# A change to a kernel

A Trainium2 kernel in Tile. Each change is traced through the code before it is run; then its result is given, and at the end why.

## The inputs

From the reference program:

~~~python
D_MODEL = 2048
BATCH = 1
SEQ = 256
DEPTH = 1
SB_HEADS = 8
SB_HEAD_DIM = 128
SB_WIDTH = SB_HEADS * SB_HEAD_DIM
SB_BLOCK = 128
SSD_D_INNER = 2048
SSD_HEAD_DIM = 64
SSD_HEADS = SSD_D_INNER // SSD_HEAD_DIM
SSD_GROUPS = 8
SSD_HEADS_PER_GROUP = SSD_HEADS // SSD_GROUPS
SSD_STATE = 128
SSD_CONV = 4
SSD_CHUNK = 256
SSD_CONV_CH = SSD_D_INNER + 2 * SSD_GROUPS * SSD_STATE
MEM_LEN = 256
MEM_HEADS = 4
MEM_HEAD_DIM = 256
MEM_WIDTH = MEM_HEADS * MEM_HEAD_DIM
N_BRANCHES = 3
NORM_EPS = 1e-6
IN_SPLITS = (SB_WIDTH, SB_WIDTH, SB_WIDTH, SB_WIDTH,
             SSD_D_INNER, SSD_CONV_CH, SSD_HEADS,
             MEM_WIDTH, MEM_WIDTH,
             N_BRANCHES * D_MODEL)
IN_WIDTH = sum(IN_SPLITS)
kernel_name = 'hybrid_stickbreak_ssd_memory_gated'
_drawn_inputs = setup_inputs
def setup_inputs(seed: int = 0) -> dict:
    key = jax.random.key(seed)
    ks = jax.random.split(key, 20)
    def dense(k, fan_in, fan_out):
        return jax.random.normal(k, (DEPTH, fan_in, fan_out), jnp.float32) * fan_in ** -0.5
    def gain(k, dim):
        return 1.0 + 0.02 * jax.random.normal(k, (DEPTH, dim), jnp.float32)
    dt0 = jnp.exp(jax.random.uniform(ks[8], (DEPTH, SSD_HEADS), jnp.float32,
                                     float(np.log(1e-3)), float(np.log(1e-1))))
    dt_bias = dt0 + jnp.log(-jnp.expm1(-dt0))
    a_log = jnp.log(jax.random.uniform(ks[9], (DEPTH, SSD_HEADS), jnp.float32, 1.0, 16.0))
    return {
        'x': jax.random.normal(ks[0], (BATCH, SEQ, D_MODEL), jnp.float32),
        'mem': jax.random.normal(ks[1], (BATCH, MEM_LEN, D_MODEL), jnp.float32),
        'norm_w': gain(ks[2], D_MODEL),
        'mem_norm_w': gain(ks[3], D_MODEL),
        'w_in': dense(ks[4], D_MODEL, IN_WIDTH),
        'b_gate': 0.01 * jax.random.normal(ks[5], (DEPTH, N_BRANCHES * D_MODEL), jnp.float32),
        'conv_w': jax.random.normal(ks[6], (DEPTH, SSD_CONV, SSD_CONV_CH), jnp.float32) * SSD_CONV ** -0.5,
        'conv_b': 0.01 * jax.random.normal(ks[7], (DEPTH, SSD_CONV_CH), jnp.float32),
        'dt_bias': dt_bias,
        'a_log': a_log,
        'd_skip': 1.0 + 0.1 * jax.random.normal(ks[10], (DEPTH, SSD_HEADS), jnp.float32),
        'ssd_norm_w': gain(ks[11], SSD_D_INNER),
        'w_mem_kv': dense(ks[12], D_MODEL, 2 * MEM_WIDTH),
        'w_branch_sb': dense(ks[13], SB_WIDTH, D_MODEL),
        'w_branch_ssd': dense(ks[14], SSD_D_INNER, D_MODEL),
        'w_branch_mem': dense(ks[15], MEM_WIDTH, D_MODEL),
        'w_out': dense(ks[16], D_MODEL, D_MODEL),
        'final_norm_w': 1.0 + 0.02 * jax.random.normal(ks[17], (D_MODEL,), jnp.float32),
    }
def setup_inputs(seed=0):
    import zlib
    import numpy as np
    out = dict(_drawn_inputs(seed))
    spreads = {}
    factors = {'norm_w': 3.555,
     'mem_norm_w': 8.0,
     'b_gate': 26.698,
     'conv_b': 58.076,
     'ssd_norm_w': 48.512,
     'final_norm_w': 8.01,
     'd_skip': 8.0}
    for name, (base, spread) in spreads.items():
        noise = np.random.default_rng([zlib.crc32(name.encode()), seed]).standard_normal(out[name].shape)
        drawn = base * np.exp(spread * noise) if base else spread * noise
        out[name] = __import__('jax').numpy.asarray(drawn.astype(out[name].dtype))
    for name, factor in factors.items():
        out[name] = (out[name] * factor).astype(out[name].dtype)
    return out
~~~

## The kernel

This version passes the check below.

~~~python
import math
from collections import deque
from contextlib import ExitStack
import concourse.bass as bass
import concourse.tile as tile
from concourse import mybir
from concourse.masks import make_identity
from concourse._compat import with_exitstack
F32 = mybir.dt.float32
F32R = mybir.dt.float32r
AF = mybir.ActivationFunctionType
ALU = mybir.AluOpType
AX = mybir.AxisListType
P = 128
D = 2048
T = 256
NKT = D // P
GW = 512
KC = 2
EPS = 1e-6
RAWB = 4
WARM = 8
NEG = -1.0e30
SB_HEADS = 8
MEM_HEADS = 4
SSD_GROUPS = 8
SSD_HEADS = 32
C_SBQ, C_SBK, C_SBV, C_SBZ = 0, 1024, 2048, 3072
C_SSDZ, C_XBC, C_DT = 4096, 6144, 10240
C_MEMQ, C_MEMZ, C_GATE = 10272, 11296, 12320
@with_exitstack
def trunk_kernel(
    ctx: ExitStack,
    tc: tile.TileContext,
    x, mem, norm_w, mem_norm_w, w_in, b_gate, conv_w, conv_b, dt_bias, a_log,
    d_skip, ssd_norm_w, w_mem_kv, w_branch_sb, w_branch_ssd, w_branch_mem,
    w_out, final_norm_w, out,
):
    nc = tc.nc
    const = ctx.enter_context(tc.tile_pool(name="const", bufs=1))
    big = ctx.enter_context(tc.tile_pool(name="big", bufs=16))
    stage = ctx.enter_context(tc.tile_pool(name="stage", bufs=3))
    tmp = ctx.enter_context(tc.tile_pool(name="tmp", bufs=2))
    sm = ctx.enter_context(tc.tile_pool(name="sm", bufs=4))
    dram = ctx.enter_context(tc.tile_pool(name="dram", bufs=1, space=bass.MemoryType.DRAM))
    psA = ctx.enter_context(tc.tile_pool(name="psA", bufs=4, space=bass.MemoryType.PSUM))
    psB = ctx.enter_context(tc.tile_pool(name="psB", bufs=4, space=bass.MemoryType.PSUM))
    cnt = [0]
    def nm(s):
        cnt[0] += 1
        return f"{s}_{cnt[0]}"
    def slot(shape, dt=F32, n="slot"):
        return big.tile(shape, dt, tag="slot", name=nm(n))
    def t4(shape, n="t4"):
        return tmp.tile(shape, F32, tag="t4", name=nm(n), bufs=3)
    def ta(shape, n):
        return tmp.tile(shape, F32, tag="ta", name=nm(n), bufs=3)
    def tb(shape, n, dt=F32):
        return tmp.tile(shape, dt, tag="tb", name=nm(n), bufs=4)
    def tq(shape, n):
        return tmp.tile(shape, F32, tag="tq", name=nm(n), bufs=2)
    def small(shape, n="small"):
        return sm.tile(shape, F32, tag="small", name=nm(n), bufs=12)
    def bank(shape, n="bank"):
        return psB.tile(shape, F32, tag="bank", name=nm(n))
    pinned = [True]
    def pin(ins):
        return tc.keep_in_program_order(ins) if pinned[0] else ins
    memw = const.tile([P, 16], F32, name="memw")
    vecs = const.tile([P, 64], F32, name="vecs")
    convw = const.tile([P, 4, 32], F32, name="convw")
    normw, ssdw, convb = vecs[:, 0:16], vecs[:, 16:32], vecs[:, 32:64]
    vrows_m = tb([16, P], "vrows_m")
    nc.scalar.dma_start(vrows_m, mem_norm_w.rearrange("(r c) -> r c", c=P))
    ones = const.tile([P, P], F32, name="ones")
    nc.gpsimd.memset(ones, 1.0)
    ident = const.tile([P, P], F32, name="ident")
    make_identity(nc, ident)
    mhalf = const.tile([P, 2], F32, name="mhalf")
    nc.gpsimd.memset(mhalf, -0.5)
    fold = const.tile([64, 32], F32, name="fold")
    nc.gpsimd.tensor_tensor(fold, ident[0:64, 0:32], ident[0:64, 32:64], ALU.add)
    warm = bank([P, P], "warm")
    for _ in range(WARM):
        nc.tensor.matmul(warm, ones, ones, start=True, stop=True)
    vp = bank([P, 16], "vp")
    pin(nc.tensor.transpose(vp, vrows_m, ident[0:16, 0:16]))
    pin(nc.vector.tensor_copy(memw, vp))
    upper = const.tile([P, P], F32, name="upper")
    nc.gpsimd.affine_select(out=upper, in_=ones, compare_op=ALU.is_gt, fill=0.0,
                            base=0, pattern=[[-1, P]], channel_multiplier=1)
    lower = const.tile([P, P], F32, name="lower")
    nc.gpsimd.affine_select(out=lower, in_=ones, compare_op=ALU.is_ge, fill=0.0,
                            base=0, pattern=[[1, P]], channel_multiplier=-1)
    smask = const.tile([P, 3, P], F32, name="smask")
    nc.gpsimd.memset(smask, 0.0)
    for i in (0, 2):
        nc.gpsimd.affine_select(out=smask[:, i], in_=smask[:, 1], compare_op=ALU.is_gt,
                                fill=NEG, base=0, pattern=[[1, P]], channel_multiplier=-1)
    dmask = const.tile([P, P], F32, name="dmask")
    nc.gpsimd.affine_select(out=dmask, in_=smask[:, 1], compare_op=ALU.is_ge,
                            fill=NEG, base=0, pattern=[[1, P]], channel_multiplier=-1)
    hrow = const.tile([P, 3, SSD_HEADS], F32, name="hrow")
    dtb, arow, drow = hrow[:, 0], hrow[:, 1], hrow[:, 2]
    rs_mem = const.tile([P, 2], F32, name="rs_mem")
    rs_x = const.tile([P, 2], F32, name="rs_x")
    rbc_m = const.tile([P, T], F32, name="rbc_m")
    rbc_x = const.tile([P, T], F32, name="rbc_x")
    dts = const.tile([P, 2, SSD_HEADS], F32, name="dts")
    nac = const.tile([P, 2, SSD_HEADS], F32, name="nac")
    edge = const.tile([P, 2, SSD_HEADS], F32, name="edge")
    def rsqrt_mean(dst, ss, n, k):
        m = small([P, k], "ms")
        nc.gpsimd.tensor_scalar(m, ss, 1.0 / n, EPS, ALU.mult, ALU.add)
        nc.gpsimd.tensor_tensor(dst, m, mhalf[:, 0:k], ALU.pow)
    def split(hi, lo, src, scale=None):
        h32 = hi.bitcast(F32)
        if scale is None:
            pin(nc.scalar.activation(hi, src, AF.Copy))
            pin(nc.vector.tensor_tensor(lo, src, h32, ALU.subtract))
        else:
            pin(nc.scalar.activation(hi, src, AF.Copy, scale=scale))
            pin(nc.vector.scalar_tensor_tensor(lo, src, scale, h32, ALU.mult, ALU.subtract))
    class Cols:
        def __init__(self, nk, n):
            self.hi = [slot([P, 8, T], F32R, n + "h") for _ in range(nk // 8)]
            self.lo = [slot([P, 8, T], F32R, n + "l") for _ in range(nk // 8)]
        def at(self, kt):
            return self.hi[kt // 8][:, kt % 8], self.lo[kt // 8][:, kt % 8]
    lanes = [deque(), deque()]
    post = deque()
    turn = [0]
    def advance(lane):
        while lane:
            try:
                next(lane[0])
                return
            except StopIteration:
                lane.popleft()
    def pump():
        turn[0] += 1
        if post:
            post.popleft()()
        advance(lanes[turn[0] % 2])
    def drain():
        while lanes[0] or lanes[1] or post:
            pump()
    def load_chunk(w, c0, width, k0, kc):
        raw = stage.tile([P, kc, width], F32, tag="raw", name=nm("raw"), bufs=RAWB)
        nc.sync.dma_start(
            raw, w[k0 * P:(k0 + kc) * P, c0:c0 + width].rearrange("(k p) n -> p k n", p=P))
        return raw
    def gemm(lhs, nk, w, c0, evac, cols=False, before=None, pumps=True,
             sizes=None):
        acc = [psA.tile([P, GW], F32, tag="acc", name=nm("acc")) for _ in range(2)]
        k0 = 0
        for kc in sizes or [KC] * (nk // KC):
            raw = load_chunk(w, c0, GW, k0, kc)
            if before is not None:
                before(k0)
            wh = stage.tile([P, kc, GW], F32R, tag="wh", name=nm("wh"))
            wl = stage.tile([P, kc, GW], F32R, tag="wl", name=nm("wl"))
            split(wh, wl, raw)
            for j in range(kc):
                kt = k0 + j
                lh, ll = lhs.at(kt)
                first, last = kt == 0, kt == nk - 1
                if cols:
                    for b in range(4):
                        a = acc[b // 2][:, (b % 2) * T:(b % 2 + 1) * T]
                        bs = slice(b * P, (b + 1) * P)
                        nc.tensor.matmul(a, wh[:, j, bs], lh, start=first and b % 2 == 0,
                                         stop=False, skip_group_check=True)
                        nc.tensor.matmul(a, wh[:, j, bs], ll, start=False, stop=False,
                                         skip_group_check=True)
                        nc.tensor.matmul(a, wl[:, j, bs], lh, start=False, stop=last,
                                         skip_group_check=True)
                    continue
                for t in range(2):
                    a = acc[t]
                    tt = slice(t * P, (t + 1) * P)
                    nc.tensor.matmul(a, lh[:, tt], wh[:, j], start=first, stop=False)
                    nc.tensor.matmul(a, lh[:, tt], wl[:, j], start=False, stop=False)
                    nc.tensor.matmul(a, ll[:, tt], wh[:, j], start=False, stop=last)
            k0 += kc
            if pumps:
                pump()
        if cols:
            acc = [a.rearrange("p (b t) -> p b t", t=T) for a in acc]
        evac(acc)
    def to_cols(dst, b0, scale):
        def evac(acc):
            for pr in range(2):
                nc.vector.tensor_tensor(dst[:, b0 + 2 * pr:b0 + 2 * pr + 2], acc[pr],
                                        scale.unsqueeze(1).to_broadcast([P, 2, T]), ALU.mult)
        return evac
    def spread(dst, rs):
        dg = tq([P, 2, P], "dg")
        ps = bank([P, T], "rbc")
        for t in range(2):
            nc.vector.tensor_scalar(dg[:, t], ident, rs[:, t:t + 1], None, ALU.mult)
            nc.tensor.matmul(ps[:, t * P:(t + 1) * P], ones, dg[:, t], start=True, stop=True)
        nc.vector.tensor_copy(dst, ps)
    def to_split_cols(dst, b0, scale):
        def evac(acc):
            for pr in range(2):
                u = tq([P, 2, T], "u")
                nc.vector.tensor_tensor(u, acc[pr], scale.unsqueeze(1).to_broadcast([P, 2, T]),
                                        ALU.mult)
                bs = slice(b0 + 2 * pr, b0 + 2 * pr + 2)
                split(dst.hi[0][:, bs], dst.lo[0][:, bs], u)
        return evac
    def to_split_rows(hi, lo, c0, scales):
        def evac(acc):
            for t in range(2):
                split(hi[:, t, c0:c0 + GW], lo[:, t, c0:c0 + GW], acc[t],
                      scale=scales[:, t:t + 1])
        return evac
    def to_rows(dst, c0, scales):
        def evac(acc):
            for t in range(2):
                nc.scalar.activation(dst[:, t, c0:c0 + GW], acc[t], AF.Copy,
                                     scale=scales[:, t:t + 1])
        return evac
    def load_rows(src, n):
        rows = [slot([P, D], F32, n) for _ in range(2)]
        def part(c0, c1):
            for t in range(2):
                nc.sync.dma_start(rows[t][:, c0:c1], src[t * P:(t + 1) * P, c0:c1])
        return rows, part
    def rows_to_cols(rows, dst, w, k0):
        ps = bank([P, 2, T], "xt")
        for j in range(2):
            for t in range(2):
                nc.tensor.transpose(ps[:, j, t * P:(t + 1) * P],
                                    rows[t][:, (k0 + j) * P:(k0 + j + 1) * P], ident)
        for j in range(2):
            hi, lo = dst.at(k0 + j)
            split(hi, lo, ps[:, j], scale=w[:, k0 + j:k0 + j + 1])
    def row_squares(rows, ss, q):
        for t in range(2):
            junk = tq([P, 512], "junk")
            pin(nc.scalar.activation(junk, rows[t][:, q * 512:(q + 1) * 512], AF.Square,
                                     accum_out=ss[:, t, q:q + 1]))
    def row_scales(dst, ss):
        s1 = small([P, 2], "s1")
        pin(nc.vector.tensor_reduce(s1, ss, AX.X, ALU.add))
        rsqrt_mean(dst, s1, D, 2)
    memT = Cols(NKT, "memT")
    hT = Cols(NKT, "hT")
    mrows, mload = load_rows(mem, "mrows")
    xrows, xload = load_rows(x, "xrows")
    ss_m = const.tile([P, 2, 4], F32, name="ss_m")
    ss_x = const.tile([P, 2, 4], F32, name="ss_x")
    kT = Cols(8, "kT")
    vh = slot([P, 2, 1024], F32R, "vh")
    vl = slot([P, 2, 1024], F32R, "vl")
    def before0(k0):
        if k0 % 2:
            return
        if k0 == 0:
            mload(2 * P, 4 * P)
            mload(4 * P, 8 * P)
        elif k0 in (2, 4):
            mload((k0 + 2) * 2 * P, (k0 + 4) * 2 * P)
        rows_to_cols(mrows, memT, memw, k0)
        if k0 >= 8:
            row_squares(mrows, ss_m, (k0 - 8) // 2)
        if k0 == 14:
            row_scales(rs_mem, ss_m)
    def x_steps():
        ps = bank([P, P], "cwp")
        vrows_a = tb([P, P], "vrows_a")
        vrows_b = tb([64, P], "vrows_b")
        nc.scalar.dma_start(vrows_b[0:16], norm_w.rearrange("(r c) -> r c", c=P))
        nc.scalar.dma_start(vrows_b[16:32], ssd_norm_w.rearrange("(r c) -> r c", c=P))
        nc.scalar.dma_start(vrows_b[32:64], conv_b.rearrange("(r c) -> r c", c=P))
        nc.scalar.dma_start(vrows_a, conv_w.rearrange("j (r c) -> (j r) c", c=P))
        for i, v in enumerate((dt_bias, a_log, d_skip)):
            nc.scalar.dma_start(hrow[:, i], v.partition_broadcast(P))
        yield
        nc.tensor.transpose(ps, vrows_a, ident)
        nc.vector.tensor_copy(convw.rearrange("p a b -> p (a b)"), ps)
        ps = bank([P, 64], "vecp")
        nc.tensor.transpose(ps, vrows_b, ident[0:64, 0:64])
        nc.vector.tensor_copy(vecs, ps)
        spread(rbc_m, rs_mem)
        yield
        for k0 in range(0, NKT, 2):
            rows_to_cols(xrows, hT, normw, k0)
            if k0 >= 8:
                row_squares(xrows, ss_x, (k0 - 8) // 2)
            yield
        row_scales(rs_x, ss_x)
        spread(rbc_x, rs_x)
    mload(0, 2 * P)
    gemm(memT, NKT, w_mem_kv, 1024, to_split_rows(vh, vl, 0, rs_mem), before=before0,
         pumps=False, sizes=[1, 1] + [2] * 7)
    pinned[0] = False
    for q in range(4):
        xload(q * 512, (q + 1) * 512)
    lanes[0].append(x_steps())
    gemm(memT, NKT, w_mem_kv, 1024 + GW, to_split_rows(vh, vl, GW, rs_mem))
    for g in range(2):
        gemm(memT, NKT, w_mem_kv, g * GW, to_split_cols(kT, 4 * g, rbc_m), cols=True)
    drain()
    wdt = tb([P, NKT, SSD_HEADS], "wdt")
    nc.sync.dma_start(wdt, w_in[:, C_DT:C_DT + SSD_HEADS].rearrange("(k p) n -> p k n", p=P))
    wd2 = tmp.tile([P, NKT, 2, SSD_HEADS], F32R, tag="t4", name=nm("wd2"), bufs=3)
    split(wd2[:, :, 0], wd2[:, :, 1], wdt)
    qM = Cols(8, "qM")
    zM = slot([P, 8, T], F32, "zM")
    zS = slot([P, 8, T], F32, "zS")
    for g in range(2):
        gemm(hT, NKT, w_in, C_MEMQ + g * GW, to_split_cols(qM, 4 * g, rbc_x), cols=True)
    for dst, c0 in ((zM, C_MEMZ), (zS, C_SBZ)):
        for g in range(2):
            gemm(hT, NKT, w_in, c0 + g * GW, to_cols(dst, 4 * g, rbc_x), cols=True)
    for z in (zM, zS):
        for q in range(2):
            ins = nc.scalar.activation(z[:, 4 * q:4 * q + 4], z[:, 4 * q:4 * q + 4], AF.Silu)
    with tc.issue_after(ins.ins):
        explog = nc.scalar.preload_act_table_set("natural_log_exp_and_others")
    oM = Cols(8, "oM")
    def mem_head(h):
        lg = bank([P, 2, T], "mlg")
        for t in range(2):
            for d in range(2):
                qh, ql = (a[:, t * P:(t + 1) * P] for a in qM.at(2 * h + d))
                kh, kl = kT.at(2 * h + d)
                nc.tensor.matmul(lg[:, t], qh, kh, start=(d == 0), stop=False)
                nc.tensor.matmul(lg[:, t], qh, kl, start=False, stop=False)
                nc.tensor.matmul(lg[:, t], ql, kh, start=False, stop=(d == 1))
        yield
        mx = small([P, 2], "mx")
        nc.vector.tensor_reduce(mx, lg, AX.X, ALU.max)
        nmx = small([P, 2], "nmx")
        nc.vector.tensor_scalar(nmx, mx, -1.0 / 16.0, None, ALU.mult)
        pr = ta([P, 2, T], "mpr")
        sums = small([P, 2], "sums")
        with tc.issue_after(explog.ins):
            for t in range(2):
                nc.scalar.activation(pr[:, t], lg[:, t], AF.Exp, bias=nmx[:, t:t + 1],
                                     scale=1.0 / 16.0, accum_out=sums[:, t:t + 1])
        rec = small([P, 2], "rec")
        nc.vector.reciprocal(rec, sums)
        for t in range(2):
            nc.vector.tensor_scalar(pr[:, t], pr[:, t], rec[:, t:t + 1], None, ALU.mult)
        yield
        pp = bank([P, 2, T], "mpp")
        for m in range(2):
            for t in range(2):
                nc.tensor.transpose(pp[:, m, t * P:(t + 1) * P], pr[:, t, m * P:(m + 1) * P],
                                    ident)
        ph = tb([P, 2, T], "mph", F32R)
        pl = tb([P, 2, T], "mpl", F32R)
        split(ph, pl, pp)
        yield
        po = bank([P, 2, T], "mpo")
        for d in range(2):
            for m in range(2):
                cs = slice(h * T + d * P, h * T + (d + 1) * P)
                nc.tensor.matmul(po[:, d], vh[:, m, cs], ph[:, m], start=(m == 0), stop=False)
                nc.tensor.matmul(po[:, d], vh[:, m, cs], pl[:, m], start=False, stop=False)
                nc.tensor.matmul(po[:, d], vl[:, m, cs], ph[:, m], start=False, stop=(m == 1))
        yield
        o = tq([P, 2, T], "mo")
        nc.vector.tensor_tensor(o, po, zM[:, 2 * h:2 * h + 2], ALU.mult)
        split(oM.hi[0][:, 2 * h:2 * h + 2], oM.lo[0][:, 2 * h:2 * h + 2], o)
        yield
    acT = dram.tile([SSD_HEADS, T], F32, name="acT")
    def dt_steps():
        acc = bank([64, T], "dtp")
        for kt in range(NKT):
            for i, part in enumerate(hT.at(kt)):
                nc.tensor.matmul(acc, wd2[:, kt].rearrange("p a b -> p (a b)"), part,
                                 start=(kt + i == 0), stop=(kt == NKT - 1 and i == 1))
            if kt % 4 == 3:
                yield
        dT = tq([64, T], "dT")
        nc.vector.tensor_tensor(dT, acc, rbc_x[0:64], ALU.mult)
        yield
        acc = bank([P, 2, SSD_HEADS], "dtr")
        for t in range(2):
            nc.tensor.matmul(acc[:, t], dT[:, t * P:(t + 1) * P], fold, start=True, stop=True)
        yield
        w = t4([P, 8, 2, SSD_HEADS], "dtw")
        xv, ab, den, r, z, po, adt = (w[:, i] for i in range(7))
        nc.vector.tensor_tensor(xv, acc, dtb.unsqueeze(1).to_broadcast([P, 2, SSD_HEADS]),
                                ALU.add)
        av = w[:, 7, 0]
        nc.scalar.activation(ab, xv, AF.Abs)
        with tc.issue_after(explog.ins):
            nc.scalar.activation(ab, ab, AF.Exp, scale=-1.0)
            nc.scalar.activation(av, arow, AF.Exp)
        yield
        nc.vector.tensor_scalar(den, ab, 2.0, None, ALU.add)
        nc.vector.reciprocal(r, den)
        nc.vector.tensor_tensor(r, r, ab, ALU.mult)
        nc.vector.tensor_tensor(z, r, r, ALU.mult)
        nc.vector.tensor_scalar(po, z, 2.0 / 19.0, 2.0 / 17.0, ALU.mult, ALU.add)
        for k in range(15, 0, -2):
            nc.vector.tensor_tensor(po, po, z, ALU.mult)
            nc.vector.tensor_scalar(po, po, 2.0 / k, None, ALU.add)
            if k % 4 == 3:
                yield
        nc.vector.tensor_tensor(po, po, r, ALU.mult)
        nc.vector.scalar_tensor_tensor(dts.rearrange("p a b -> p (a b)"),
                                       xv.rearrange("p a b -> p (a b)"), 0.0,
                                       po.rearrange("p a b -> p (a b)"), ALU.max, ALU.add)
        nc.vector.tensor_tensor(adt, dts, av.unsqueeze(1).to_broadcast([P, 2, SSD_HEADS]),
                                ALU.mult)
        yield
        ps = bank([P, 3, SSD_HEADS], "acps")
        nc.tensor.matmul(ps[:, 0], lower, adt[:, 0], start=True, stop=True)
        nc.tensor.matmul(ps[:, 1], lower, adt[:, 1], start=True, stop=True)
        nc.tensor.matmul(ps[:, 2], ones, adt[:, 0], start=True, stop=True)
        nc.vector.tensor_copy(nac, ps[:, 0:2])
        nc.vector.tensor_tensor(edge[:, 0], nac[:, 0], ps[:, 2], ALU.subtract)
        nc.vector.tensor_scalar(edge[:, 1], nac[:, 1], -1.0, None, ALU.mult)
        with tc.issue_after(explog.ins):
            nc.scalar.activation(edge, edge, AF.Exp)
        yield
        pt = bank([SSD_HEADS, T], "act")
        for t in range(2):
            nc.tensor.transpose(pt[:, t * P:(t + 1) * P], nac[:, t], ident)
        at = tq([SSD_HEADS, T], "at")
        nc.vector.tensor_scalar(at, pt, -1.0, None, ALU.mult)
        nc.scalar.dma_start(acT, at)
        yield
    lanes[0].append(dt_steps())
    for h in range(MEM_HEADS):
        lanes[1 - h % 2].append(mem_head(h))
    qS = slot([P, 8, T], F32, "qS")
    kS = slot([P, 8, T], F32, "kS")
    vS = slot([P, 2, 1024], F32, "vS")
    for g in range(2):
        gemm(hT, NKT, w_in, C_SBQ + g * GW, to_cols(qS, 4 * g, rbc_x), cols=True)
    for g in range(2):
        gemm(hT, NKT, w_in, C_SBK + g * GW, to_cols(kS, 4 * g, rbc_x), cols=True)
    for g in range(2):
        gemm(hT, NKT, w_in, C_SBV + g * GW, to_rows(vS, g * GW, rs_x))
    oS = Cols(8, "oS")
    sb_last = []
    def sb_head(h):
        hs = slice(h * P, (h + 1) * P)
        lg = bank([P, 3 * P], "slg")
        nc.tensor.matmul(lg[:, 0:256], kS[:, h, 0:P], qS[:, h], start=True, stop=True)
        nc.tensor.matmul(lg[:, 256:384], kS[:, h, P:T], qS[:, h, P:T], start=True, stop=True)
        yield
        lm = ta([P, 3 * P], "lm")
        nc.vector.scalar_tensor_tensor(lm, lg, 128.0 ** -0.5,
                                       smask.rearrange("p a b -> p (a b)"), ALU.mult, ALU.add)
        sp = tb([P, 3 * P], "sp")
        nc.scalar.activation(sp, lm, AF.Abs)
        with tc.issue_after(explog.ins):
            nc.scalar.activation(sp, sp, AF.Exp, scale=-1.0)
            nc.scalar.activation(sp, sp, AF.Ln, bias=ones[:, 0:1])
        nc.vector.scalar_tensor_tensor(sp, lm, 0.0, sp, ALU.max, ALU.add)
        nc.gpsimd.tensor_tensor(lm, lm, sp, ALU.subtract)
        yield
        cu = bank([P, 3 * P], "scu")
        nc.tensor.matmul(cu[:, 0:128], upper, sp[:, 0:128], start=True, stop=True)
        nc.tensor.matmul(cu[:, 128:256], upper, sp[:, 128:256], start=True, stop=False)
        nc.tensor.matmul(cu[:, 128:256], ones, sp[:, 256:384], start=False, stop=True)
        nc.tensor.matmul(cu[:, 256:384], upper, sp[:, 256:384], start=True, stop=True)
        yield
        nc.vector.tensor_tensor(lm, lm, cu, ALU.subtract)
        with tc.issue_after(explog.ins):
            sb_last.append(nc.scalar.activation(lm, lm, AF.Exp))
        yield
        po = bank([P, T], "spo")
        nc.tensor.matmul(po, vS[:, 0, hs], lm[:, 0:256], start=True, stop=False,
                         skip_group_check=True)
        nc.tensor.matmul(po[:, P:T], vS[:, 1, hs], lm[:, 256:384], start=False, stop=True,
                         skip_group_check=True)
        yield
        o = tq([P, T], "so")
        nc.vector.tensor_tensor(o, po, zS[:, h], ALU.mult)
        split(oS.hi[0][:, h], oS.lo[0][:, h], o)
        yield
    for h in range(SB_HEADS):
        lanes[h % 2].append(sb_head(h))
    zD = [slot([P, D], F32, "zD") for _ in range(2)]
    def z_evac(c0):
        def evac(acc):
            for t in range(2):
                nc.scalar.activation(zD[t][:, c0:c0 + GW], acc[t], AF.Copy,
                                     scale=rs_x[:, t:t + 1])
        return evac
    for g in range(4):
        gemm(hT, NKT, w_in, C_SSDZ + g * GW, z_evac(g * GW))
    cT = [slot([P, 8, T], F32, "cT") for _ in range(4)]
    def conv_evac(g):
        def evac(acc):
            for pr in range(2):
                u2 = tq([P, 2, T], "cu")
                nc.vector.tensor_tensor(u2, acc[pr], rbc_x.unsqueeze(1).to_broadcast([P, 2, T]),
                                        ALU.mult)
                post.append(lambda pr=pr, u2=u2: taps(u2, g, pr))
        def taps(u2, g, pr):
            for b in range(2):
                i = 4 * g + 2 * pr + b
                u = u2[:, b]
                a = cT[i // 8][:, i % 8]
                nc.scalar.activation(a, u, AF.Identity, bias=convb[:, i:i + 1],
                                     scale=convw[:, 3, i:i + 1])
                for s in range(1, 4):
                    nc.vector.scalar_tensor_tensor(a[:, s:T], u[:, 0:T - s],
                                                   convw[:, 3 - s, i:i + 1], a[:, s:T],
                                                   ALU.mult, ALU.add)
        return evac
    def silu(a):
        while len(sb_last) < SB_HEADS:
            yield
        with tc.issue_after(sb_last[-1].ins):
            nc.scalar.activation(a, a, AF.Silu)
        yield
    for i, g in enumerate((4, 5, 6, 7, 0, 1, 2, 3)):
        gemm(hT, NKT, w_in, C_XBC + g * GW, conv_evac(g), cols=True)
        if i < 4:
            lanes[i % 2].append(silu(zD[i // 2][:, (i % 2) * 1024:(i % 2 + 1) * 1024]))
    while post:
        pump()
    for g in (4, 5, 6, 7, 0, 1, 2, 3):
        lanes[g % 2].append(silu(cT[g // 2][:, 4 * (g % 2):4 * (g % 2) + 4]))
    oD = []
    def ssd_group(g):
        heads = slice(4 * g, 4 * g + 4)
        cs = slice(g * T, (g + 1) * T)
        xp = bank([P, 2, T], "xp")
        for b in range(2):
            i = 2 * g + b
            for t in range(2):
                nc.tensor.transpose(xp[:, t, b * P:(b + 1) * P],
                                    cT[i // 8][:, i % 8, t * P:(t + 1) * P], ident)
        d = t4([P, 4, 2, P], "dec")
        nc.sync.dma_start(d.rearrange("p h q t -> p h (q t)"), acT[heads].partition_broadcast(P))
        yield
        xn = tb([P, 2, T], "xn")
        nc.scalar.activation(xn, xp, AF.Copy)
        xs = tb([P, 2, T], "xs")
        xe = tq([P, 3, P], "xe")
        by_head = lambda a: a.rearrange("p (h c) -> p h c", c=64)
        wide = lambda a: a[:, heads].unsqueeze(2).to_broadcast([P, 4, 64])
        xoff = xe[:, 0:2].rearrange("p a b -> p (a b)")
        for t in range(2):
            nc.gpsimd.tensor_tensor(by_head(xs[:, t]), by_head(xn[:, t]), wide(dts[:, t]),
                                    ALU.mult)
            nc.gpsimd.tensor_tensor(by_head(xn[:, t]), by_head(xn[:, t]), wide(drow), ALU.mult)
        nc.gpsimd.tensor_tensor(by_head(xoff), by_head(xs[:, 0]), wide(edge[:, 0]), ALU.mult)
        d8 = d.rearrange("p h q t -> p (h q) t")
        nc.gpsimd.tensor_tensor(d8, d8, dmask.unsqueeze(1).to_broadcast([P, 8, P]), ALU.add)
        cb = bank([P, 4, P], "cb")
        bT, cTT = cT[2], cT[3]
        nc.tensor.matmul(cb[:, 0:2], bT[:, g, 0:P], cTT[:, g], start=True, stop=True)
        nc.tensor.matmul(cb[:, 2], bT[:, g, P:T], cTT[:, g, P:T], start=True, stop=True)
        yield
        nc.scalar.activation(xe[:, 2], cb[:, 1], AF.Copy)
        for e in range(4):
            for q in range(2):
                nc.scalar.activation(d[:, e, q], d[:, e, q], AF.Exp,
                                     bias=nac[:, q, 4 * g + e:4 * g + e + 1])
        nc.vector.tensor_tensor(d, d, cb[:, 0:3:2].unsqueeze(1).to_broadcast([P, 4, 2, P]),
                                ALU.mult)
        yield
        y = bank([P, 2, T], "y")
        for e in range(4):
            xc = slice(e * 64, (e + 1) * 64)
            for q in range(2):
                nc.tensor.matmul(y[:, q, xc], d[:, e, q], xs[:, q, xc], start=True, stop=True)
        off = bank([P, T], "off")
        nc.tensor.matmul(off, xe[:, 2], xoff, start=True, stop=True)
        yield
        nc.vector.tensor_tensor(by_head(xoff), by_head(off), wide(edge[:, 1]), ALU.mult)
        nc.gpsimd.tensor_tensor(xn[:, 1], xn[:, 1], xoff, ALU.add)
        nc.vector.tensor_tensor(xn, y, xn, ALU.add)
        ss = small([P, 2], "gss")
        for t in range(2):
            nc.gpsimd.tensor_tensor(xn[:, t], xn[:, t], zD[t][:, cs], ALU.mult)
            nc.scalar.activation(xs[:, t], xn[:, t], AF.Square, accum_out=ss[:, t:t + 1])
        rs = small([P, 2], "grs")
        rsqrt_mean(rs, ss, T, 2)
        for t in range(2):
            nc.scalar.activation(zD[t][:, cs], xn[:, t], AF.Copy, scale=rs[:, t:t + 1])
        yield
    def ssd_cols(g):
        if not oD:
            oD.append(Cols(NKT, "oD"))
        ot = bank([P, 2, T], "dot")
        for b in range(2):
            c = (2 * g + b) * P
            for t in range(2):
                nc.tensor.transpose(ot[:, b, t * P:(t + 1) * P], zD[t][:, c:c + P], ident)
        for b in range(2):
            hi, lo = oD[0].at(2 * g + b)
            split(hi, lo, ot[:, b], scale=ssdw[:, 2 * g + b:2 * g + b + 1])
        yield
    for i in range(SSD_GROUPS):
        lanes[i % 2].append(ssd_group(i))
    for i in range(SSD_GROUPS):
        lanes[i % 2].append(ssd_cols(i))
    merged = [slot([P, D], F32, "merged") for _ in range(2)]
    mT = []
    def merged_cols(k0):
        ps = bank([P, 2, T], "mt")
        for j in range(2):
            for t in range(2):
                nc.tensor.transpose(ps[:, j, t * P:(t + 1) * P],
                                    merged[t][:, (k0 + j) * P:(k0 + j + 1) * P], ident)
        split(mT[0].hi[k0 // 8][:, k0 % 8:k0 % 8 + 2], mT[0].lo[k0 // 8][:, k0 % 8:k0 % 8 + 2],
              ps)
    def gate_evac(c0, sig):
        nc.scalar.dma_start(sig[:, 0], b_gate[c0:c0 + GW].partition_broadcast(P))
        def evac(acc):
            for t in (1, 0):
                nc.vector.scalar_tensor_tensor(sig[:, t], acc[t], rs_x[:, t:t + 1], sig[:, 0],
                                               ALU.mult, ALU.add)
            nc.scalar.activation(sig, sig, AF.Sigmoid)
        return evac
    def branch_evac(br, g, sig):
        cs = slice(g * GW, (g + 1) * GW)
        def evac(acc):
            for t in range(2):
                if br == 0:
                    nc.vector.tensor_tensor(merged[t][:, cs], acc[t], sig[:, t], ALU.mult)
                else:
                    nc.vector.tensor_tensor(sig[:, t], acc[t], sig[:, t], ALU.mult)
                    nc.gpsimd.tensor_tensor(merged[t][:, cs], merged[t][:, cs], sig[:, t],
                                            ALU.add)
            if br == 2:
                post.append(lambda: None)
                for pr in range(2):
                    post.append(lambda pr=pr: merged_cols(4 * g + 2 * pr))
        return evac
    branches = ((4096, oM, 8, w_branch_mem), (0, oS, 8, w_branch_sb), (2048, None, 16, w_branch_ssd))
    for br, (g0, src, nk, wb) in enumerate(branches):
        if br == 2:
            drain()
            mT.append(Cols(NKT, "mT"))
            src = oD[0]
        for g in range(4):
            sig = t4([P, 2, GW], "sig")
            gemm(hT, NKT, w_in, C_GATE + g0 + g * GW, gate_evac(g0 + g * GW, sig))
            gemm(src, nk, wb, g * GW, branch_evac(br, g, sig))
    yo = [slot([P, D], F32, "yo") for _ in range(2)]
    fw = slot([P, D], F32, "fw")
    nc.scalar.dma_start(fw, final_norm_w.partition_broadcast(P))
    ssy = const.tile([P, 2, 5], F32, name="ssy")
    def out_half(t, g, acc, xr, parts=1):
        n = GW // parts
        for i in range(parts):
            cs = slice(g * GW + i * n, g * GW + (i + 1) * n)
            ps = slice(i * n, (i + 1) * n)
            nc.vector.tensor_tensor(yo[t][:, cs], acc[:, ps], xr[:, ps], ALU.add)
            junk = tq([P, n], "junk")
            nc.scalar.activation(junk, yo[t][:, cs], AF.Square,
                                 accum_out=ssy[:, t, g + i:g + i + 1])
        if g < 3:
            cs = slice(g * GW, (g + 1) * GW)
            nc.gpsimd.tensor_tensor(yo[t][:, cs], yo[t][:, cs], fw[:, cs], ALU.mult)
    def x_chunk(g):
        xr = t4([P, 2, GW], "xr")
        nc.scalar.dma_start(
            xr, x[:, g * GW:(g + 1) * GW].rearrange("(t p) n -> p t n", p=P))
        return xr
    def out_evac(g):
        xr = x_chunk(g)
        def evac(acc):
            for t in range(2):
                out_half(t, g, acc[t], xr[:, t])
        return evac
    for g in range(3):
        gemm(mT[0], NKT, w_out, g * GW, out_evac(g))
    g = 3
    xr = x_chunk(g)
    his, los = [], []
    for k0 in range(0, NKT, KC):
        if k0 % 4 == 0:
            his.append(slot([P, 4, GW], F32R, "wlh"))
            los.append(slot([P, 4, GW], F32R, "wll"))
        raw = load_chunk(w_out, g * GW, GW, k0, KC)
        split(his[-1][:, k0 % 4:k0 % 4 + KC], los[-1][:, k0 % 4:k0 % 4 + KC], raw)
    for t in range(2):
        acc = psA.tile([P, GW], F32, tag="acc", name=nm("acc"))
        tt = slice(t * P, (t + 1) * P)
        for kt in range(NKT):
            lh, ll = mT[0].at(kt)
            wh, wl = his[kt // 4][:, kt % 4], los[kt // 4][:, kt % 4]
            nc.tensor.matmul(acc, lh[:, tt], wh, start=(kt == 0), stop=False)
            nc.tensor.matmul(acc, lh[:, tt], wl, start=False, stop=False)
            nc.tensor.matmul(acc, ll[:, tt], wh, start=False, stop=(kt == NKT - 1))
        out_half(t, g, acc, xr[:, t], 2)
        s1 = small([P, 1], "fs")
        nc.vector.tensor_reduce(s1, ssy[:, t], AX.X, ALU.add)
        rs = small([P, 1], "frs")
        rsqrt_mean(rs, s1, D, 1)
        for q in (3, 0, 1, 2):
            cs = slice(q * GW, (q + 1) * GW)
            if q == 3:
                nc.vector.scalar_tensor_tensor(yo[t][:, cs], yo[t][:, cs], rs, fw[:, cs],
                                               ALU.mult, ALU.mult)
            elif q == 1:
                nc.vector.tensor_scalar(yo[t][:, cs], yo[t][:, cs], rs, None, ALU.mult)
            else:
                nc.scalar.activation(yo[t][:, cs], yo[t][:, cs], AF.Copy, scale=rs)
            eng = nc.sync if q % 2 else nc.scalar
            eng.dma_start(out[t * P:(t + 1) * P, cs], yo[t][:, cs])
_INS = ['x', 'mem', 'norm_w', 'mem_norm_w', 'w_in', 'b_gate', 'conv_w', 'conv_b', 'dt_bias',
        'a_log', 'd_skip', 'ssd_norm_w', 'w_mem_kv', 'w_branch_sb', 'w_branch_ssd',
        'w_branch_mem', 'w_out', 'final_norm_w']
_OUT = ((T, D), 'float32')
def kernel(**inputs):
    import numpy as _np
    import concourse.bacc as _bacc
    from concourse.bass_utils import run_bass_kernel_spmd as _run
    nc = _bacc.Bacc("TRN2", target_bir_lowering=False, num_devices=1)
    arrays, args = {}, []
    for name in _INS:
        a = _np.ascontiguousarray(inputs[name])
        if name != 'final_norm_w':
            a = a.reshape(a.shape[1:])
        arrays[f"in_{name}_dram"] = a
        args.append(nc.dram_tensor(f"in_{name}_dram", a.shape, mybir.dt.from_np(a.dtype),
                                   kind="ExternalInput").ap())
    o = nc.dram_tensor("out_0_dram", _OUT[0], F32, kind="ExternalOutput").ap()
    with tile.TileContext(nc) as tc:
        trunk_kernel(tc, *args, o)
    r = _run(nc, [arrays], core_ids=[0])
    return r.results[0]["out_0_dram"].reshape(1, T, D)
~~~

## The check

Each version is built for the chip and then run in the instruction-level simulator with its race detector on. The run must end, and the outputs must be finite and agree with the reference within bounds. A version can fail by a data race, a semaphore race, a deadlock, NaN or inf, wrong values, a read of memory that it has not written, or a refusal by the build. The simulator fills memory that was never written with NaN and refuses most reads of bytes that still belong to an earlier tile. Tile gives a tile its slot at its first write; tiles of one tag take their slots in the order in which the code first writes them, while other ready work may be reordered; a deadlock over slots is found when the kernel is built.

## Change 1, to the kernel above

~~~diff
--- before.py
+++ after.py
@@ -66,6 +66,7 @@
     pinned = [True]
     def pin(ins):
         return tc.keep_in_program_order(ins) if pinned[0] else ins
+    nc.scalar.preload_act_table_set("silu_and_others")
     memw = const.tile([P, 16], F32, name="memw")
     vecs = const.tile([P, 64], F32, name="vecs")
     convw = const.tile([P, 4, 32], F32, name="convw")
@@ -264,27 +265,26 @@
         elif k0 in (2, 4):
             mload((k0 + 2) * 2 * P, (k0 + 4) * 2 * P)
         rows_to_cols(mrows, memT, memw, k0)
-        if k0 >= 8:
-            row_squares(mrows, ss_m, (k0 - 8) // 2)
-        if k0 == 14:
-            row_scales(rs_mem, ss_m)
+    def mem_scales(acc):
+        row_scales(rs_mem, ss_m)
+        to_split_rows(vh, vl, 0, rs_mem)(acc)
+        spread(rbc_m, rs_mem)
     def x_steps():
         ps = bank([P, P], "cwp")
         vrows_a = tb([P, P], "vrows_a")
         vrows_b = tb([64, P], "vrows_b")
-        nc.scalar.dma_start(vrows_b[0:16], norm_w.rearrange("(r c) -> r c", c=P))
-        nc.scalar.dma_start(vrows_b[16:32], ssd_norm_w.rearrange("(r c) -> r c", c=P))
-        nc.scalar.dma_start(vrows_b[32:64], conv_b.rearrange("(r c) -> r c", c=P))
-        nc.scalar.dma_start(vrows_a, conv_w.rearrange("j (r c) -> (j r) c", c=P))
+        nc.sync.dma_start(vrows_b[0:16], norm_w.rearrange("(r c) -> r c", c=P))
+        nc.sync.dma_start(vrows_b[16:32], ssd_norm_w.rearrange("(r c) -> r c", c=P))
+        nc.sync.dma_start(vrows_b[32:64], conv_b.rearrange("(r c) -> r c", c=P))
+        nc.sync.dma_start(vrows_a, conv_w.rearrange("j (r c) -> (j r) c", c=P))
         for i, v in enumerate((dt_bias, a_log, d_skip)):
-            nc.scalar.dma_start(hrow[:, i], v.partition_broadcast(P))
+            nc.sync.dma_start(hrow[:, i], v.partition_broadcast(P))
         yield
         nc.tensor.transpose(ps, vrows_a, ident)
         nc.vector.tensor_copy(convw.rearrange("p a b -> p (a b)"), ps)
         ps = bank([P, 64], "vecp")
         nc.tensor.transpose(ps, vrows_b, ident[0:64, 0:64])
         nc.vector.tensor_copy(vecs, ps)
-        spread(rbc_m, rs_mem)
         yield
         for k0 in range(0, NKT, 2):
             rows_to_cols(xrows, hT, normw, k0)
@@ -294,8 +294,12 @@
         row_scales(rs_x, ss_x)
         spread(rbc_x, rs_x)
     mload(0, 2 * P)
-    gemm(memT, NKT, w_mem_kv, 1024, to_split_rows(vh, vl, 0, rs_mem), before=before0,
-         pumps=False, sizes=[1, 1] + [2] * 7)
+    def later(acc):
+        for q in range(4):
+            post.append(lambda q=q: row_squares(mrows, ss_m, q))
+        post.append(lambda: mem_scales(acc))
+    gemm(memT, NKT, w_mem_kv, 1024, later, before=before0, pumps=False,
+         sizes=[1, 1] + [2] * 7)
     pinned[0] = False
     for q in range(4):
         xload(q * 512, (q + 1) * 512)
@@ -497,18 +501,16 @@
                 u2 = tq([P, 2, T], "cu")
                 nc.vector.tensor_tensor(u2, acc[pr], rbc_x.unsqueeze(1).to_broadcast([P, 2, T]),
                                         ALU.mult)
-                post.append(lambda pr=pr, u2=u2: taps(u2, g, pr))
-        def taps(u2, g, pr):
-            for b in range(2):
-                i = 4 * g + 2 * pr + b
-                u = u2[:, b]
-                a = cT[i // 8][:, i % 8]
-                nc.scalar.activation(a, u, AF.Identity, bias=convb[:, i:i + 1],
-                                     scale=convw[:, 3, i:i + 1])
-                for s in range(1, 4):
-                    nc.vector.scalar_tensor_tensor(a[:, s:T], u[:, 0:T - s],
-                                                   convw[:, 3 - s, i:i + 1], a[:, s:T],
-                                                   ALU.mult, ALU.add)
+                for b in range(2):
+                    post.append(lambda i=4 * g + 2 * pr + b, u=u2[:, b]: taps(u, i))
+        def taps(u, i):
+            a = cT[i // 8][:, i % 8]
+            nc.scalar.activation(a, u, AF.Identity, bias=convb[:, i:i + 1],
+                                 scale=convw[:, 3, i:i + 1])
+            for s in range(1, 4):
+                nc.vector.scalar_tensor_tensor(a[:, s:T], u[:, 0:T - s],
+                                               convw[:, 3 - s, i:i + 1], a[:, s:T],
+                                               ALU.mult, ALU.add)
         return evac
     def silu(a):
         while len(sb_last) < SB_HEADS:
@@ -551,16 +553,18 @@
         nc.gpsimd.tensor_tensor(by_head(xoff), by_head(xs[:, 0]), wide(edge[:, 0]), ALU.mult)
         d8 = d.rearrange("p h q t -> p (h q) t")
         nc.gpsimd.tensor_tensor(d8, d8, dmask.unsqueeze(1).to_broadcast([P, 8, P]), ALU.add)
+        for q in range(2):
+            nc.gpsimd.tensor_tensor(d[:, :, q], d[:, :, q],
+                                    nac[:, q, heads].unsqueeze(2).to_broadcast([P, 4, P]),
+                                    ALU.add)
         cb = bank([P, 4, P], "cb")
         bT, cTT = cT[2], cT[3]
         nc.tensor.matmul(cb[:, 0:2], bT[:, g, 0:P], cTT[:, g], start=True, stop=True)
         nc.tensor.matmul(cb[:, 2], bT[:, g, P:T], cTT[:, g, P:T], start=True, stop=True)
         yield
         nc.scalar.activation(xe[:, 2], cb[:, 1], AF.Copy)
-        for e in range(4):
-            for q in range(2):
-                nc.scalar.activation(d[:, e, q], d[:, e, q], AF.Exp,
-                                     bias=nac[:, q, 4 * g + e:4 * g + e + 1])
+        nc.scalar.activation(d, d, AF.Exp)
+        yield
         nc.vector.tensor_tensor(d, d, cb[:, 0:3:2].unsqueeze(1).to_broadcast([P, 4, 2, P]),
                                 ALU.mult)
         yield
@@ -647,18 +651,41 @@
     fw = slot([P, D], F32, "fw")
     nc.scalar.dma_start(fw, final_norm_w.partition_broadcast(P))
     ssy = const.tile([P, 2, 5], F32, name="ssy")
-    def out_half(t, g, acc, xr, parts=1):
-        n = GW // parts
-        for i in range(parts):
-            cs = slice(g * GW + i * n, g * GW + (i + 1) * n)
-            ps = slice(i * n, (i + 1) * n)
+    msy = const.tile([P, 2], F32, name="msy")
+    def out_half(t, g, acc, xr):
+        cs = slice(g * GW, (g + 1) * GW)
+        nc.vector.tensor_tensor(yo[t][:, cs], acc, xr, ALU.add)
+        junk = tq([P, GW], "junk")
+        nc.scalar.activation(junk, yo[t][:, cs], AF.Square, accum_out=ssy[:, t, g:g + 1])
+        nc.gpsimd.tensor_tensor(yo[t][:, cs], yo[t][:, cs], fw[:, cs], ALU.mult)
+        if g == 2:
+            s1 = small([P, 1], "fs")
+            nc.vector.tensor_reduce(s1, ssy[:, t, 0:3], AX.X, ALU.add)
+            nc.vector.tensor_scalar(msy[:, t:t + 1], s1, 1.0 / D, EPS, ALU.mult, ALU.add)
+    def last_half(t, acc, xr):
+        for i in range(2):
+            cs = slice(3 * GW + i * T, 3 * GW + (i + 1) * T)
+            ps = slice(i * T, (i + 1) * T)
             nc.vector.tensor_tensor(yo[t][:, cs], acc[:, ps], xr[:, ps], ALU.add)
-            junk = tq([P, n], "junk")
+            junk = tq([P, T], "junk")
             nc.scalar.activation(junk, yo[t][:, cs], AF.Square,
-                                 accum_out=ssy[:, t, g + i:g + i + 1])
-        if g < 3:
-            cs = slice(g * GW, (g + 1) * GW)
-            nc.gpsimd.tensor_tensor(yo[t][:, cs], yo[t][:, cs], fw[:, cs], ALU.mult)
+                                 accum_out=ssy[:, t, 3 + i:4 + i])
+            nc.gpsimd.tensor_scalar(msy[:, t:t + 1], ssy[:, t, 3 + i:4 + i], 1.0 / D,
+                                    msy[:, t:t + 1], ALU.mult, ALU.add)
+        rs = small([P, 1], "frs")
+        nc.gpsimd.tensor_tensor(rs, msy[:, t:t + 1], mhalf[:, 0:1], ALU.pow)
+        cs = slice(3 * GW, D)
+        nc.vector.tensor_tensor(yo[t][:, cs], yo[t][:, cs], fw[:, cs], ALU.mult)
+        for c0, c1, eng, dma in ((0, 512, nc.vector, nc.sync), (512, 896, nc.scalar, nc.scalar),
+                                 (896, 1408, nc.vector, nc.sync),
+                                 (1408, 1664, nc.scalar, nc.scalar),
+                                 (1664, 2048, nc.vector, nc.sync)):
+            o = yo[t][:, c0:c1]
+            if eng is nc.vector:
+                eng.tensor_scalar(o, o, rs, None, ALU.mult)
+            else:
+                eng.activation(o, o, AF.Copy, scale=rs)
+            dma.dma_start(out[t * P:(t + 1) * P, c0:c1], o)
     def x_chunk(g):
         xr = t4([P, 2, GW], "xr")
         nc.scalar.dma_start(
@@ -690,22 +717,7 @@
             nc.tensor.matmul(acc, lh[:, tt], wh, start=(kt == 0), stop=False)
             nc.tensor.matmul(acc, lh[:, tt], wl, start=False, stop=False)
             nc.tensor.matmul(acc, ll[:, tt], wh, start=False, stop=(kt == NKT - 1))
-        out_half(t, g, acc, xr[:, t], 2)
-        s1 = small([P, 1], "fs")
-        nc.vector.tensor_reduce(s1, ssy[:, t], AX.X, ALU.add)
-        rs = small([P, 1], "frs")
-        rsqrt_mean(rs, s1, D, 1)
-        for q in (3, 0, 1, 2):
-            cs = slice(q * GW, (q + 1) * GW)
-            if q == 3:
-                nc.vector.scalar_tensor_tensor(yo[t][:, cs], yo[t][:, cs], rs, fw[:, cs],
-                                               ALU.mult, ALU.mult)
-            elif q == 1:
-                nc.vector.tensor_scalar(yo[t][:, cs], yo[t][:, cs], rs, None, ALU.mult)
-            else:
-                nc.scalar.activation(yo[t][:, cs], yo[t][:, cs], AF.Copy, scale=rs)
-            eng = nc.sync if q % 2 else nc.scalar
-            eng.dma_start(out[t * P:(t + 1) * P, cs], yo[t][:, cs])
+        last_half(t, acc, xr[:, t])
 _INS = ['x', 'mem', 'norm_w', 'mem_norm_w', 'w_in', 'b_gate', 'conv_w', 'conv_b', 'dt_bias',
         'a_log', 'd_skip', 'ssd_norm_w', 'w_mem_kv', 'w_branch_sb', 'w_branch_ssd',
         'w_branch_mem', 'w_out', 'final_norm_w']
~~~

### Trace

1. The hunks, in order.
 - a: `nc.scalar.preload_act_table_set("silu_and_others")` is added at the head of the kernel. It touches no tile.
 - b: `before0` loses `row_squares` and `row_scales`. The new `mem_scales` writes `rs_mem`, `vh`/`vl` columns 0:512 and `rbc_m`. The `x_steps` loads move to the sync queue, and its `spread(rbc_m, ...)` goes.
 - c: the first gemm's evac becomes `later`, which puts five closures on `post`. Two "acc" banks stay unread until the fifth.
 - d: conv `taps` becomes one post per block, four per gemm (tag "tq").
 - e: `ssd_group` adds `nac` on GpSimd, uses one Exp and gains a `yield`. This touches tags "t4", "bank", "tb" and "tq".
 - f: the final norm is rebuilt with the new const `msy`, `ssy`, `yo` and new column cuts.
 - g: the tail loop calls `last_half`.

2. Hunk a. Could the active set then lack a function? The next activations are Copy and Square. The Trainium skill, "ScalarE: Activation LUTs", says that cheap functions sit in every set and that a back-end pass puts a load before each activation that needs one. The set name itself is not among those it lists, but Silu needs some set, and the other preload uses the same naming form. A small doubt about the name remains.

3. Hunks b and c, data order. Gemm 2 pumps after each of 8 chunks. Pumps 1 to 4 run `row_squares(mrows, ss_m, q)` for q=0..3. Pump 5 runs `mem_scales(acc)`: reduce, rsqrt, split of the old acc, then `spread(rbc_m, rs_mem)`. Gemm 2's evac reads `rs_mem` after pump 8, and gemm 3's evac reads `rbc_m` after that. The `mrows` loads cover 0:256, 256:512, 512:1024, 1024:1536 (k0=2) and 1536:2048 (k0=4), so every quarter is loaded before its square. All eight `ss_m` columns are written before the reduce. Every read follows its write.

4. "acc" has 4 slots. Gemm 1 holds two and gemm 2 takes the other two. Does gemm 3 wait on something not yet written? Gemm 1's pair is last read at pump 5 of gemm 2, before gemm 3's first matmul, and those reads depend on `ss_m`, "tq" and "small" and on nothing in gemm 3. No cycle.

5. The other tags in that window. Lane 0 advances on even turns: pump 2 issues the `x_steps` loads and pump 4 does the two transposes. `cwp` is named at pump 2 but first written at pump 4, and nothing in "bank" is held across. "tb" holds `vrows_m`, `vrows_b` and `vrows_a`, 3 of 4. Junk tiles in "tq" die inside their own step, and `dg` follows at pump 5. "big" has memT 4, hT 4, mrows 2, xrows 2, kT 2, vh and vl, exactly 16. Does holding `mrows` longer push anything out? The next tile, `qM`, is first written after `drain()`. It closes.
 The sync loads are plain loads with no cast, so the HWDGE queue may carry them. `hrow` is read later by `dt_steps`.

6. Hunk d. `evac` writes two `cu` tiles, filling both "tq" slots, and the first now stays live through two pumps. Could a lane's `so` tile ask for a slot in between, while `taps` itself waits on that lane? Count the lanes. The six SB gemms give 48 pumps, 24 per lane. `dt_steps` has 14 yields and a mem head 5, so lane 0 uses 14+10=24 and lane 1 uses 10 before its first sb head could start. However, sb heads are appended only after those gemms, so both lanes start them afresh. Each head has 6 yields, 24 per lane. Four z gemms supply 16 and the first conv gemm 4, reaching 20. The second conv gemm supplies steps 21 to 24. Its pumps 1 to 4 carry the four taps, with lane steps 21 and 22. Step 24, which writes `so`, falls on pumps 7 and 8, after the taps are all out. No collision.

7. Do four posts fit? Eight pumps per gemm empty them before the next evac writes `cu`. The lambda binds `i` and `u` as defaults. For g=4, pr=0, b=0, i=16 and the target is `cT[2][:, 0]`; for g=7, pr=1, b=1, i=31 and it is `cT[3][:, 7]`, as before. `while post: pump()` empties the last four before any `silu(cT...)` is appended. The shifted reads are of `u`, and `a` is read at the same columns that are written, so no shifted overlap arises.

8. Hunk e, values. Before: `Exp(d + nac)` with a bias per (e, q). Now `d[:, :, q]` [P,4,P] gains `nac[:, q, heads]` broadcast over t, element (e) = `nac[:, q, 4g+e]`. It is the same sum with the same fp32 rounding. Masked entries stay near -1e30 and Exp gives 0 there. Both operands are SBUF, which GpSimd may touch. `nac` was written in `dt_steps`, long finished in code order. `Exp(d, d)` runs over 1024 contiguous elements.

9. Hunk e, slots. `d` lives from step 1 to step 5 of 6, so one per lane; two plus one `sig` fill the 3 slots of "t4". A new `sig` is first written only after the previous branch evac is out. `cb` now lives from step 2 to step 4, one bank. At step 5 `y` and `off` make two. Two lanes never exceed 4. `xn` and `xs` take 2 per lane, 4 of 4 in "tb", and `xe` takes one per lane, 2 of 2 in "tq"; nothing else uses those there.
 Pump budget: silu 4 + groups 24 + cols 4 = 32 steps per lane, against 48 supplied by two branches, and `drain()` stands before `src = oD[0]`. "big" at that time: hT 4, oM 2, oS 2, zD 2, cT 4, merged 2 = 16; `oD` waits for oM or cT, whose last readers precede it and do not depend on it.

10. Hunk f, arithmetic. For g=0..2 `ssy[:, t, g]` is written; at g=2 `msy = sum/D + EPS`. `last_half` writes ssy columns 3 and 4, each added as `ssy/D + msy`. EPS enters once and all 2048 columns count. `rs = msy ** -0.5` uses `mhalf[:, 0:1]`. Each Square is written before the `fw` multiply that overwrites its input, and Tile tracks that order. `fw` reaches columns 0:1536 on GpSimd and 1536:2048 on the vector engine, once each. The cuts 0, 512, 896, 1408, 1664, 2048 leave no gap or overlap, and each is scaled and then stored.

11. Is `nc.gpsimd.tensor_scalar(msy, ssy, 1.0/D, msy, ...)` legal? It takes one immediate and one [P,1] fp32 pointer in SBUF, with the output on the same element as the pointer. Each partition reads one value and writes one, so nothing later in the instruction rereads it. `eng is nc.vector` needs the attribute to return the same object each time; the printed lines do not show this, and nothing contradicts it.

12. Space. big 131072; stage 16384+12288+12288=40960; t4 12288; ta 6144; tb 8192; tq 4096; small 384. Const tiles, including 32 for `msy`, come to about 8512. The total is 211648 against about 208 KiB, leaving about 1,200. PSUM stays at 4+4 banks.

13. Weighing. No step found a fault. The riskiest new access is the delayed read of gemm 1's accumulators, closed by `post.append(lambda: mem_scales(acc))` running at pump 5 of gemm 2, before gemm 3 wants the banks. Next is the half-consumed `cu` tile, closed by the lane count in step 6. The remaining doubt is build-side: the table-set name and the engine comparison. The forecast is that it passes.

Verdict before the run: it passes the check (chance of passing: 87 in 100).

### Result

The version passed the check.

## Why change 1 passed

A near version read memory that it had not written, or went out of bounds:

~~~text
RuntimeError: Attempt to read data for sbuf tensor rs_mem_124 (id: 19) accessed memory that's uninitialized
~~~

From that version to this one:

~~~diff
--- before.py
+++ after.py
@@ -266,12 +266,8 @@
             mload((k0 + 2) * 2 * P, (k0 + 4) * 2 * P)
         rows_to_cols(mrows, memT, memw, k0)
-    def mem_scales():
-        for q in range(4):
-            row_squares(mrows, ss_m, q)
-            yield
+    def mem_scales(acc):
         row_scales(rs_mem, ss_m)
-        yield
-        done0[0]()
-        yield
+        to_split_rows(vh, vl, 0, rs_mem)(acc)
+        spread(rbc_m, rs_mem)
     def x_steps():
         ps = bank([P, P], "cwp")
@@ -290,5 +286,4 @@
         nc.tensor.transpose(ps, vrows_b, ident[0:64, 0:64])
         nc.vector.tensor_copy(vecs, ps)
-        spread(rbc_m, rs_mem)
         yield
         for k0 in range(0, NKT, 2):
@@ -300,7 +295,8 @@
         spread(rbc_x, rs_x)
     mload(0, 2 * P)
-    done0 = [None]
     def later(acc):
-        done0[0] = lambda: to_split_rows(vh, vl, 0, rs_mem)(acc)
+        for q in range(4):
+            post.append(lambda q=q: row_squares(mrows, ss_m, q))
+        post.append(lambda: mem_scales(acc))
     gemm(memT, NKT, w_mem_kv, 1024, later, before=before0, pumps=False,
          sizes=[1, 1] + [2] * 7)
@@ -308,9 +304,6 @@
     for q in range(4):
         xload(q * 512, (q + 1) * 512)
-    lanes[1].append(mem_scales())
     lanes[0].append(x_steps())
     gemm(memT, NKT, w_mem_kv, 1024 + GW, to_split_rows(vh, vl, GW, rs_mem))
-    while lanes[1]:
-        pump()
     for g in range(2):
         gemm(memT, NKT, w_mem_kv, g * GW, to_split_cols(kT, 4 * g, rbc_m), cols=True)
~~~

The easiest place to break is the order in which `rs_mem` is written and read. Its write used to sit inside the first gemm (`if k0 == 14`). It now comes later, while the second gemm's evac and a `spread` still need it.

`gemm` pumps once per chunk, so the second gemm pumps 8 times before its evac. `post.popleft()()` runs on every pump, so the four `row_squares` run on pumps 1 to 4. On pump 5, `mem_scales(acc)` runs `row_scales(rs_mem, ss_m)`, then the split that reads `rs_mem`, then `spread(rbc_m, rs_mem)`. The evac follows pump 8.

The near version put the same work on `lanes[1]`, which advances only on odd pumps. The squares came on pumps 1, 3, 5 and 7, and `row_scales` would come on pump 9. `x_steps` on lane 0 reached `spread(rbc_m, rs_mem)` on pump 4, and the gemm's own evac also came before pump 9. Both read `rs_mem` unwritten. The message names only the tensor; the first reader in code order, the `spread`, is the likely one.

The rule comes from the message and the check's text: a version can fail by a read of memory that it has not written, as the near version did at `rs_mem`. The code supplies the order, since a read traced before its write has no producer to wait for.

On a chip. No chip run of this version is shown, and a pass in the simulator leaves that open.

The trace in hindsight. Step 3 decided it: it puts `row_scales` at pump 5, before the evac after pump 8, and the near version's message confirms that this order is the real risk. Step 13 ranks the held accumulators first, although the near run failed on `rs_mem`, which step 3 had closed. The recounts agree: 14 and 5 yields in step 6, 32 steps against 48 in step 9, and 211648 bytes in step 12. The result settles for build and simulator the doubts on the table-set name in step 2 and on `eng is nc.vector` in step 11, which rested on names not defined in the printed lines.

To carry over. When a value's computation is moved from inline code into queued or alternating steps, count the pump on which it is written and the pump of each reader, including the evac of the gemm that supplies the pumps.
